# A change to a kernel

A Trainium2 kernel in Tile. Each change is traced through the code before it is run; then its result is given, and at the end why.

## The inputs

From the reference program:

~~~python
D_MODEL = 1024
BATCH = 1
SEQ = 256
DEPTH = 2
DEC_BATCH = 1
DEC_SEQ = 1024
PAST_LEN = 256
GRID_W = 64
N_HEADS = 8
N_KV = 2
HEAD_DIM = 64
GQA_G = N_HEADS // N_KV
ATT_W = N_HEADS * HEAD_DIM
KV_W = N_KV * HEAD_DIM
WINDOW = 128
BLOCK = 128
ROPE_BASE = 10000.0
LRU_W = 512
LRU_BLOCKS = 8
LRU_BD = LRU_W // LRU_BLOCKS
LRU_CONV = 4
LRU_C = 8.0
FNET_GROUPS = 4
FNET_W = 512
FNET_GD = FNET_W // FNET_GROUPS
HY_W = 512
HY_ORDER = 2
HY_CONV = 3
HY_BANDS = 16
HY_EMB = 1 + 2 * HY_BANDS
HY_HID = 64
HY_FILT = 2 * HY_ORDER * HY_W
HY_DECAY_MIN = math.log(100.0) / 1.5
HY_DECAY_MAX = math.log(100.0) / 0.3
EVEN_IN = ATT_W + 2 * KV_W + 2 * LRU_W
EVEN_OUT = ATT_W + LRU_W
ODD_IN = FNET_W + (HY_ORDER + 1) * HY_W
ODD_OUT = FNET_W + HY_W
D_FF = 4 * D_MODEL
N_MOD = 6
N_EVEN = (DEPTH + 1) // 2
N_ODD = DEPTH // 2
EPS = 1e-6
NEG = -1e30
kernel_name = 'hybrid_diffusion_prefix_step'
~~~

The reference program's inputs, by name, type and shape:

~~~text
x_prompt: float32 [1, 256, 1024]
x_sample: float32 [1, 1024, 1024]
c: float32 [1, 1024]
cache_k: float32 [1, 1, 256, 2, 64]
cache_v: float32 [1, 1, 256, 2, 64]
state_lru: float32 [1, 1, 2, 512]
c_ctx: float32 [1024]
mod_w: float32 [2, 1024, 6144]
mod_b: float32 [2, 6144]
norm_mix: float32 [2, 1024]
norm_mlp: float32 [2, 1024]
norm_final: float32 [1024]
mlp_w1: float32 [2, 1024, 4096]
mlp_w2: float32 [2, 4096, 1024]
ev_w_in: float32 [1, 1024, 1792]
ev_w_out: float32 [1, 1024, 1024]
attn_sink: float32 [1, 8]
lru_conv_w: float32 [1, 4, 512]
lru_conv_b: float32 [1, 512]
lru_w_r: float32 [1, 2, 8, 64, 64]
lru_b_r: float32 [1, 2, 512]
lru_w_i: float32 [1, 2, 8, 64, 64]
lru_b_i: float32 [1, 2, 512]
lru_lambda: float32 [1, 2, 512]
od_w_in: float32 [1, 1024, 2048]
od_w_out: float32 [1, 1024, 1024]
hy_conv_w: float32 [1, 3, 1536]
hy_conv_b: float32 [1, 1536]
hy_w1: float32 [1, 33, 64]
hy_b1: float32 [1, 64]
hy_w2: float32 [1, 64, 64]
hy_b2: float32 [1, 64]
hy_w3: float32 [1, 64, 2048]
hy_freq: float32 [1, 2, 64]
hy_log_decay: float32 [1, 2048]
hy_bias: float32 [1, 2, 512]
~~~

## The kernel

This version passes the check below. Parts that the changes do not touch are left out, as marked.

~~~python
import contextlib
import math
import numpy as np
import concourse.bass as bass
from concourse import mybir
F32 = mybir.dt.float32
F32R = mybir.dt.float32r
AF = mybir.ActivationFunctionType
ALU = mybir.AluOpType
AX = mybir.AxisListType
PSUM = bass.MemoryType.PSUM
DRAM = bass.MemoryType.DRAM
D = 1024
LP = 256
LS = 1024
NT = LP + LS
KD = D // 128
CH = [(0, 256, 0), (256, 512, 1), (768, 512, 1)]
HC = [(0, 258), (258, 512), (770, 512)]
HW = 1282
SLOTS = 24
HSLOTS = 8
EPS = 1e-6
RC = math.sqrt(0.5)
MAGIC = 12582912.0
TWO_PI = 2.0 * math.pi
C1 = 6.28125
C2 = TWO_PI - C1
FWD = {0: 0, 4: 1, 1: 2, 2: 5, 3: 8}
INV = {0: 11, 4: 13, 1: 15, 2: 18, 3: 21}
NBLK = 24
def _hi(a):
    u = np.ascontiguousarray(a, dtype=np.float32).view(np.uint32).astype(np.uint64)
    u = (u + 0x7FF + ((u >> 12) & 1)) & 0xFFFFF000
    return u.astype(np.uint32).view(np.float32)
def _split(a):
    h = _hi(a.astype(np.float32))
    l = _hi((a - h.astype(np.float64)).astype(np.float32))
    return h, l
# ... lines 40 to 42 left out
    def ph(f0):
        return 2 * np.pi * b[:, None] * (f0 + 8 * f[None, :]) / 2048.0
# ... lines 45 to 74 left out
def _const_arrays():
# ... lines 76 to 113 left out
    c["rope"] = np.stack([np.tile(cs, (2, 1)), np.tile(sn, (2, 1))], axis=1).astype(np.float32)
# ... lines 115 to 126 left out
def _pack(i):
    def A(x):
        return np.asarray(x)
# ... lines 130 to 138 left out
    def tiles(w):
        K, M = w.shape
        return w.reshape(K // 128, 128, M // 128, 128).transpose(2, 1, 0, 3).reshape(M // 128, 128, K)
    o["w1"] = np.stack([tiles(w) for w in A(i["mlp_w1"])])
# ... lines 143 to 160 left out
    def cht(v):
        return v.reshape(v.shape[:-1] + (v.shape[-1] // 128, 128))
# ... lines 163 to 192 left out
def f(ap):
    return ap.bitcast(F32)
def build(tc, a, out, dbg=None):
    nc = tc.nc
    V, S, G, T = nc.vector, nc.scalar, nc.gpsimd, nc.tensor
    ld = nc.sync.dma_start
    dbg = dbg or {}
    root = contextlib.ExitStack()
    cp = root.enter_context(tc.tile_pool(name="cp", bufs=1))
    tp = root.enter_context(tc.tile_pool(name="tp", bufs=4))
    wp = root.enter_context(tc.tile_pool(name="wp", bufs=2))
    gp = root.enter_context(tc.tile_pool(name="gp", bufs=SLOTS))
    dp = root.enter_context(tc.tile_pool(name="dp", bufs=1, space=DRAM))
    psum = {}
    def open_banks(pairs=0):
        st = contextlib.ExitStack()
        psum["pairs"] = pairs
        psum["b"] = st.enter_context(tc.tile_pool(name="pb", bufs=pairs or 6, space=PSUM))
        if pairs < 4:
            psum["t"] = st.enter_context(tc.tile_pool(name="pt", bufs=2, space=PSUM))
        psum["st"] = st
    def slot(name, shape, dt=F32, tag="g"):
        return gp.tile(shape, dt, tag=tag, name=name, bufs=SLOTS if tag == "g" else HSLOTS)
    def tmp(name, shape=(128, 512)):
        return tp.tile(list(shape), F32, tag="t", name=name)
    def pbank():
        return psum["b"].tile([128, 2, 512], F32, tag="d", name="pd")
    def bank():
        if psum["pairs"]:
            return pbank()[:, 0]
        return psum["b"].tile([128, 512], F32, tag="b", name="pb")
    def tbank():
        return psum["t"].tile([128, 512], F32, tag="t", name="pt")
    def const(name, shape):
        t = cp.tile(shape, F32, name="c_" + name)
        ld(t, a[name])
        return t
# ... lines 230 to 244 left out
    ones = cp.tile([128, 128], F32, name="ones")
    G.memset(ones, 1.0)
    kscr = dp.tile([2, 5, 2, 128, 1024], F32, name="kscr")
    kscp = dp.tile([2, 2, 2, 128, 512], F32, name="kscp")
    xscr = dp.tile([8, 128, NT], F32, name="xscr")
    bscr = dp.tile([2, 8, 128], F32, name="bscr")
    qscr = dp.tile([4, 128, NT], F32, name="qscr")
    lscr = dp.tile([4, 2, 128, 1283], F32, name="lscr")
    xmid = dp.tile([8, 128, NT], F32, name="xmid")
    uscr = dp.tile([7, 8, 128, 2, NT // 2], F32, name="uscr")
    yscr = dp.tile([8, 128, NT], F32, name="yscr")
    fscr = dp.tile([128, 10, 512], F32, name="fscr")
    x1scr = dp.tile([128, 10, 512], F32, name="x1scr")
    x2scr = dp.tile([4, 128, NT], F32, name="x2scr")
    def sub(eng, o, x, y):
        eng.tensor_tensor(o, x, y, ALU.subtract)
    def split(src, hi, lo, eng=None):
        S.copy(hi, src)
        sub(eng or V, lo, src, f(hi))
    def mm3(ps, seq):
        n = len(seq) * 3
        i = 0
        for (wh, wl), (mh, ml) in seq:
            for w, m in ((wh, mh), (wh, ml), (wl, mh)):
                T.matmul(ps, w, m, start=(i == 0), stop=(i == n - 1))
                i += 1
    WQ = 2
    GBP = (1, 1, 2, 1, 1)
    LDM = ld
    YM = 5
    st = cp.tile([128, 8, 32], F32, name="silu")
    mod = [[cp.tile([128, 8, 2], F32, name=f"mod{l}{i}") for i in range(6)] for l in range(2)]
    sg = cp.tile([128, 8, 2], F32, name="sg")
    G.memset(st, 0.0)
    S.activation(sg, cc, AF.Sigmoid)
    V.tensor_tensor(sg, sg, cc, ALU.mult)
    V.tensor_copy(st[:, :, 0:2], sg)
    def modulation_pe(i, bk=tbank, tags=("wr",)):
        mss = []
        for jj in range(2):
            ws = []
            for n in range(4):
                h, kk = divmod(n, 2)
                if len(tags) == 1:
                    w = slot("mw", [128, 4, 256], F32, "h")
                else:
                    w = wp.tile([128, 4, 256], F32, tag=tags[n % len(tags)], name="mw")
                (ld if len(tags) == 1 else LDM)(w.rearrange("p k c -> p (k c)"), a["mw"][4 * i + 2 * jj + h, kk])
                ws.append(w)
                if len(tags) == 1 or n == 3:
                    if n == 3 and len(tags) > 1:
                        yield
                    if len(tags) > 1 or n == 0:
                        ps = bk()
                    for m in (range(n, n + 1) if len(tags) == 1 else (3, 2, 1, 0)):
# ... lines 300 to 311 left out
        p2 = bk()
# ... lines 313 to 316 left out
    def modulation(l, which):
        for i in which:
            for hf in range(2):
                acc = cp.tile([128, 2, 512], F32, tag="macc", name="macc")
# ... lines 321 to 335 left out
                yield
    def drain(g):
        for _ in g:
            pass
    def pull(g, n=1):
        for _ in range(n):
            next(g, None)
    def mkcoef(name, l, sc, gi):
        t = cp.tile([128, 8, 2], F32, name=name)
        V.tensor_scalar(t, mod[l][sc], 1.0, None, ALU.add)
        V.tensor_tensor(t, t, gn[:, gi].unsqueeze(2).to_broadcast([128, 8, 2]), ALU.mult)
        return t
    ntab = [0]
    def load_tab(cls, inv, where):
# ... lines 350 to 352 left out
        for i in range(nb):
            if where in "gh":
                t = slot("tab", [128, 2, 512], F32R, where)
            else:
                tag = ("wr", "wh", "wl")[i if where == "w" else ntab[0] % 3]
                ntab[0] += 1
                t = wp.tile([128, 2, 512], F32R, tag=tag, name="tab")
# ... lines 360 to 362 left out
    def sp2(src, name, eng=None, tag="g"):
        hi, lo = slot(name + "h", [128, 2, 512], F32R, tag), slot(name + "l", [128, 2, 512], F32R, tag)
        split(src, hi, lo, eng)
        return hi, lo
# ... lines 367 to 369 left out
            def tb(blk, c0):
                return tab[blk][:, 0, kt * 256 + c0:kt * 256 + c0 + 128], tab[blk][:, 1, kt * 256 + c0:kt * 256 + c0 + 128]
# ... lines 372 to 381 left out
    def s4(name, tag="g"):
        return slot(name, [128, 2, 512], F32, tag)
    rcol = cp.tile([128, 2, 2, 4], F32, name="rcol")
    hbias = const("hbias", [128, 8])
    def hidden(filler, fa):
        hw2, hv, ntn, hw1 = fsm[:, 0:128], fsm[:, 128:132], fsm[:, 132:152], fsm[0:33, 152:216]
        zt = zts
# ... lines 389 to 424 left out
    def filt_begin(n):
        o = Filt()
        o.n, o.E, o.O, o.acc, o.w, o.s, o.tab = n, {}, {}, [None, None], {}, {}, {}
        o.ed = s4("ed") if n else hld0
        if n:
            ld(o.ed, a["hld"][:, :, n].to_broadcast([128, 2, 512]))
        else:
            S.activation(o.ed, o.ed, AF.Exp)
        r = s4("w3r")
        ld(r, a["hw3"][:, :, n])
        o.w3r = r
        return o
# ... lines 437 to 451 left out
        o.E[q], o.O[q] = e, od
# ... lines 453 to 462 left out
    def filt_sq(o, q):
        L = 0 if q else 1
        for i, src in enumerate((o.E[q], o.O[q])):
            sq = s4("fsq")
            S.activation(sq, src, AF.Square)
            if o.acc[L] is None:
                o.acc[L] = sq
            else:
                (G if i and q % 2 == 0 else V).tensor_tensor(o.acc[L], o.acc[L], sq, ALU.add)
    def filt_stats(o):
# ... lines 473 to 479 left out
        w = tp.tile([128, 4, 8], F32, tag="fv", name="fv", bufs=1)
# ... lines 481 to 497 left out
        ld(bscr[n], br)
    def filt_out(dst, cls, tab, Ar, Ai, nr):
        for ri in range(2):
            kt = slot("kt", [128, nr, 512])
            for m in range(nr):
                ps = bank()
                fwd_mm(ps, cls, tab, Ar, Ai, ri, m)
                S.copy(kt[:, m, :], ps)
            ld(dst[ri], kt.rearrange("p a b -> p (a b)"))
    def filt_pre(o, odd):
        E = V if o.n else G
# ... lines 509 to 528 left out
    def filt_s(o, cls):
        r, i = o.inp[cls] if cls < 5 else ((o.O if cls == 9 else o.E)[0], None)
        o.s[cls] = (sp2(r, "ar", None, "h"), sp2(i, "ai", V if o.n else G, "h") if i is not None else None)
    def filt_k(o, cls, tc_):
        Ar, Ai = o.s.pop(cls)
        if tc_ not in o.tab:
            o.tab = {tc_: load_tab(tc_, False, "w")}
        tab = o.tab[tc_]
        if cls < 5:
            nr = 1 if cls in (0, 4) else 2
            filt_out(kscr[o.n, cls, :, :, 0:512 * nr], cls, tab, Ar, Ai, nr)
        else:
            filt_out(kscp[o.n, tc_ // 4], tc_, tab, Ar, None, 1)
    class Norm:
        pass
    def norm_begin(coef, shift):
        s = Norm()
        s.coef, s.shift, s.acc, s.x, s.h = coef, shift, None, {}, {}
        return s
    def norm_tile(s, k, x, defer=False):
        sq = slot("nsq", [128, NT], F32, "h" if defer else "g")
        S.activation(sq, x, AF.Square)
        if s.acc is None:
            s.acc = sq
        else:
            G.tensor_tensor(s.acc, s.acc, sq, ALU.add)
        s.x[k] = x
        if s.coef is not None and not defer:
            norm_h(s, k)
    def norm_h(s, k):
        x = s.x[k]
        hi, lo = slot(f"hh{k}", [128, HW], F32R), slot(f"hl{k}", [128, HW], F32R)
        for si, (c0, d0, n) in enumerate(((0, 0, 256), (256, 258, 1024))):
            S.activation(hi[:, d0:d0 + n], x[:, c0:c0 + n], AF.Copy, scale=s.coef[:, k, si:si + 1])
            V.scalar_tensor_tensor(lo[:, d0:d0 + n], x[:, c0:c0 + n], s.coef[:, k, si:si + 1], f(hi[:, d0:d0 + n]), ALU.mult, ALU.subtract)
        split(s.shift[:, k, :], hi[:, 256:258], lo[:, 256:258])
        s.h[k] = hi, lo
    def norm_end(s):
# ... lines 567 to 569 left out
        w = tp.tile([128, 3, 10], F32, tag="nv", name="nv", bufs=2)
# ... lines 571 to 578 left out
        R = cp.tile([128, NT], F32, tag="R", name="R")
        for c0, N, _ in CH:
# ... lines 581 to 588 left out
    def wload(src, n=1024):
        raw = wp.tile([128, 1024], F32, tag="wr", name="wr")[:, 0:n]
        ld(raw, src)
        hi = wp.tile([128, 1024], F32R, tag="wh", name="wh")[:, 0:n]
        lo = wp.tile([128, 1024], F32R, tag="wl", name="wl")[:, 0:n]
        split(raw, hi, lo)
        return hi, lo
# ... lines 596 to 609 left out
    NC = [(c0, N) for c0, N, _ in CH]
    def bvec(ps):
        b = tp.tile([128, 2], F32, tag="bv", name="bv", bufs=4)
        S.copy(b, ps[0][:, 256:258])
        return b
    def evac(ps, R, dst, bias=True):
        b = bvec(ps)
        for c, (c0, N, s) in enumerate(CH):
            V.tensor_tensor(dst(c0, N), ps[c][:, 0:N], R[:, c0:c0 + N], ALU.mult)
        S.activation(dst(0, 256), dst(0, 256), AF.Identity, bias=b[:, 0:1])
        S.activation(dst(256, 1024), dst(256, 1024), AF.Identity, bias=b[:, 1:2])
    def update(ps, gate, m, xold, xnew):
        for c, (c0, N, s) in enumerate(CH):
            V.scalar_tensor_tensor(xnew[:, c0:c0 + N], ps[c][:, 0:N], gate[:, m, s:s + 1],
                                   xold[:, c0:c0 + N], ALU.mult, ALU.add)
    NH = NT // 2
    HN = [(0, 256), (256, 384)]
    NQ = NH // 2
    def acc_part(s, m, x, c0, c1, sq, last):
        if m == 0:
            S.activation(s.acc[:, c0:c1], x[:, c0:c1], AF.Square)
        else:
            S.activation(sq, x[:, c0:c1], AF.Square)
            (V if last else G).tensor_tensor(s.acc[:, c0:c1], s.acc[:, c0:c1], sq, ALU.add)
    def rms_part(s, c0, c1, dg):
        nb = (c1 - c0) // 128
        ps = tbank()
        for t in range(nb):
            T.matmul(ps[:, t:t + 1], s.acc[:, c0 + 128 * t:c0 + 128 * t + 128], ones[:, 0:1], start=True, stop=True)
        w = tp.tile([128, 3, 10], F32, tag="nv", name="nv", bufs=2)
        v, r, q = [w[:, i, 0:nb] for i in range(3)]
# ... lines 641 to 649 left out
                        r.unsqueeze(2).to_broadcast([128, nb, 128]), ALU.mult)
        for z in range(0, c1 - c0, 384):
            n = min(384, c1 - c0 - z)
            p2 = bank()
            T.matmul(p2[:, 0:n], ones, dg[:, z:z + n], start=True, stop=True)
            S.copy(s.R[:, c0 + z:c0 + z + n], p2[:, 0:n])
    LO, HI = slice(0, NH), slice(NH, NT)
    PIECES = ((0, 256, 0), (256, NH, 1))
    def mlp_begin(s, xt):
        s.B = {n: [None] * 4 for n in ("11", "21", "T2", "T1", "T3", "22", "T4")}
        s.y = []
        def b_op(n, i, src, sh, tag="g"):
            t = slot(f"B{n}{i}", [128, 2, NH], F32R, tag)
            ps = ((0, NH, sh),) if not isinstance(sh, tuple) else tuple((p0, p1, sh[si]) for p0, p1, si in PIECES)
            for p0, p1, b_ in ps:
                if b_ is None:
                    S.copy(t[:, 0, p0:p1], src[:, p0:p1])
                else:
                    S.activation(t[:, 0, p0:p1], src[:, p0:p1], AF.Identity, bias=b_)
            for p0, p1, b_ in ps:
                if b_ is None:
                    r = V.tensor_tensor(t[:, 1, p0:p1], src[:, p0:p1], f(t[:, 0, p0:p1]), ALU.subtract)
                else:
                    r = V.scalar_tensor_tensor(t[:, 1, p0:p1], src[:, p0:p1], b_, f(t[:, 0, p0:p1]), ALU.add, ALU.subtract)
            s.B[n][i] = t
            return r
        s.b_op = b_op
        def pair(k):
            return s.shift[:, k, 0:1], s.shift[:, k, 1:2]
        s.pair = pair
        for k in range(8):
            y = xt[k]
            for c0, c1, si in PIECES:
                V.scalar_tensor_tensor(y[:, c0:c1], y[:, c0:c1], s.coef[:, k, si:si + 1], s.R[:, c0:c1], ALU.mult, ALU.mult)
            if k < 4:
                b_op("11", k, y[:, LO], pair(k), "h")
            yield
    def mlp(l, xt, s, filler, nxt, final=False):
        PRE = 2
        R, B, b_op, pair = s.R, s.B, s.b_op, s.pair
        lo, hi = LO, HI
        sh = tp.tile([128, 4, 4], F32, tag="sd", name="sd", bufs=1)
        t1s, t2s, t3s, t4s = [sh[:, i] for i in range(4)]
        V.tensor_tensor(t1s, s.shift[:, 0:4, 1], s.shift[:, 0:4, 0], ALU.subtract)
        V.tensor_tensor(t2s, s.shift[:, 4:8, 1], t1s, ALU.subtract)
        V.tensor_tensor(t3s, s.shift[:, 4:8, 1], s.shift[:, 0:4, 1], ALU.subtract)
        V.tensor_tensor(t4s, s.shift[:, 4:8, 0], t2s, ALU.subtract)
        def after(ins, n):
            return tc.issue_after(ins[-n].ins) if len(ins) >= n else contextlib.nullcontext()
        nw = [0]
        def wtile(src, eng=None):
            t = wp.tile([128, 2, 512], F32R, tag=("wh", "wl")[nw[0] % 2], name="wt")
            nw[0] += 1
            S.copy(t[:, 0], src)
            sub(eng or V, t[:, 1], src, f(t[:, 0]))
            return t
        def wraw(src):
            r = wp.tile([128, 1024], F32, tag="wr", name="wr")
            ld(r, src)
            return r[:, 0:512], r[:, 512:1024]
        def wset(a11, a12, a21, a22, full):
            if full:
                yield wtile(a11)
            s1 = tmp("s1")
            G.tensor_tensor(s1, a21, a22, ALU.add)
            sub(G, a21, a11, a21)
            sub(G, a11, s1, a11)
            yield wtile(s1)
            yield wtile(a11)
            if full:
                yield wtile(a12)
            yield wtile(a21)
            sub(G, a12, a12, a11)
            yield wtile(a12)
            yield wtile(a22)
        def wprep():
            for j in range(16):
                yield from wset(*wraw(a["w1"][l, 2 * j]), *wraw(a["w1"][l, 2 * j + 1]), j >= PRE)
        def product(n, w, onto=None):
            ps = pbank() if onto is None else onto
            for k in range(4):
                for pi, (wi, hi_) in enumerate(((0, 0), (0, 1), (1, 0))):
                    for c in range(2):
                        T.matmul(ps[:, c, 0:NQ], w[:, wi, 128 * k:128 * k + 128], B[n][k][:, hi_, NQ * c:NQ * c + NQ],
                                 start=(onto is None and k == 0 and pi == 0), stop=(k == 3 and pi == 2), skip_group_check=True)
            return ps
        def q2(ps):
            return ps[:, :, 0:NQ]
        def h1(t):
            return t[:, lo].rearrange("p (a b) -> p a b", a=2)
        def h2(t):
            return t[:, hi].rearrange("p (a b) -> p a b", a=2)
        UN = {n: i for i, n in enumerate(("11", "21", "T1", "T2", "T3", "22", "T4"))}
        def keep(n, j, src):
            ld(uscr[UN[n], j // 2, :, j % 2], src)
        def act2(dst, src):
            S.activation(dst, src, AF.Relu)
            S.activation(dst, dst, AF.Square)
        def first(j, u0, w):
            x = product("11", w)
            S.copy(h1(u0), q2(x))
            return x
        def second(j, u0, w):
            V.tensor_tensor(h1(u0), h1(u0), q2(product("21", w)), ALU.add)
            act2(u0[:, lo], u0[:, lo])
            keep("11", j, u0[:, lo])
        wpre = []
        for j in range(PRE):
            wpre.append([wtile(x) for x in wraw(a["w1"][l, 2 * j])])
        los = []
        for i in range(4):
            los.append(b_op("21", i, xt[i + 4][:, lo], pair(i + 4)))
        u0s = [slot("u0", [128, NT], F32, "h") for _ in range(PRE)]
        xs = []
        for j in range(PRE):
            xs.append(first(j, u0s[j], wpre[j][0]))
            pull(s.rms)
        for j in range(PRE):
            second(j, u0s[j], wpre[j][1])
        for i in range(4):
            if i % 2 == 0:
                t2 = slot("t2", [128, 2, NH], F32, "h")
            p, q, z = xt[i], xt[i + 4], t2[:, i % 2]
            E = G if i == 3 else V
            with after(los, 1):
                E.tensor_tensor(p[:, hi], p[:, hi], R[:, hi], ALU.mult)
                sub(E, p[:, lo], p[:, hi], p[:, lo])
                E.tensor_tensor(q[:, hi], q[:, hi], R[:, hi], ALU.mult)
            sub(V, z, q[:, hi], p[:, lo])
            b_op("T2", i, z, (t2s[:, i:i + 1], s.shift[:, i + 4, 1:2]))
            sub(G, q[:, lo], q[:, lo], z)
        for i in range(4):
            b_op("T1", i, xt[i][:, lo], (t1s[:, i:i + 1], None))
        for i in range(4):
            p, q = xt[i], xt[i + 4]
            sub(G, p[:, hi], q[:, hi], p[:, hi])
            b_op("T3", i, p[:, hi], t3s[:, i:i + 1])
        for i in range(4):
            q = xt[i + 4]
            b_op("22", i, q[:, hi], s.shift[:, i + 4, 1:2])
            b_op("T4", i, q[:, lo], (t4s[:, i:i + 1], None), "h" if i == 3 else "g")
        wg = wprep()
        queue = []
        def nextw():
            while len(queue) < 4:
                w = next(wg, None)
                if w is None:
                    break
                queue.append(w)
            return queue.pop(0)
        for j in range(16):
            u0 = u0s[j] if j < PRE else slot("u0", [128, NT], F32, "h")
            x = xs[j] if j < PRE else first(j, u0, nextw())
            u1 = slot("u1", [128, NT], F32, "gh"[j % 2])
            z = product("T1", nextw())
            S.copy(h2(u1), q2(z))
            product("T2", nextw(), x)
            S.copy(h2(u0), q2(x))
            if j >= PRE:
                second(j, u0, nextw())
            product("T3", nextw(), x)
            V.tensor_tensor(h2(u1), h2(u1), q2(x), ALU.add)
            V.scalar_tensor_tensor(u1[:, hi], u1[:, hi], 0.0, u1[:, hi], ALU.max, ALU.mult)
            keep("22", j, u1[:, hi])
            product("22", nextw(), z)
            V.tensor_tensor(h2(u0), h2(u0), q2(z), ALU.add)
            V.scalar_tensor_tensor(u0[:, hi], u0[:, hi], 0.0, u0[:, hi], ALU.max, ALU.mult)
            sub(V, u0[:, lo], u0[:, hi], u0[:, lo])
            keep("T1", j, u0[:, lo])
            sub(G, u0[:, hi], u1[:, hi], u0[:, hi])
            keep("T3", j, u0[:, hi])
            sub(V, u1[:, hi], u1[:, hi], u0[:, lo])
            keep("T2", j, u1[:, hi])
            product("T4", nextw(), x)
            act2(h1(u1), q2(x))
            keep("21", j, u1[:, lo])
            sub(G, u1[:, lo], u1[:, lo], u1[:, hi])
            keep("T4", j, u1[:, lo])
            pull(filler, 4)
        drain(filler)
        psum["st"].close()
        open_banks(4)
        xt = []
        for m in (0, 1, 2, 3, 4, 5, 6, 7):
            t = slot(f"xm{l}{m}", [128, NT])
            ld(t, xmid[m])
            xt.append(t)
        g = mod[l][5]
        A11, A12, A21, A22 = range(4)
        def block(kk, b, tag="wr"):
            if tag == "wr":
                t = wp.tile([128, 1024], F32, tag="wr", name="wr")
            else:
                t = slot("wq", [128, 1024])
            ld(t, a["w2"][l, kk, b])
            return t
        s2 = [None] * 8
        def weights(n, kk):
            if n == "11":
                return block(kk, A11)
            if n == "21":
                return block(kk, A12)
            if n == "T4":
                return block(kk, A22)
            if n == "T2":
                s2[kk] = slot("s2", [128, 1024])
                p, q, r = block(kk, A21), block(kk, A22), block(kk, A11, "g")
                G.tensor_tensor(s2[kk], p, q, ALU.add)
                sub(V, s2[kk], s2[kk], r)
                return s2[kk]
            if n == "T3":
                p, q = block(kk, A11), block(kk, A21, "g")
                sub(G, q, p, q)
                return q
            if n == "T1":
                p, q = block(kk, A21), block(kk, A22, "g")
                G.tensor_tensor(q, p, q, ALU.add)
                return q
            p = block(kk, A12)
            sub(G, p, p, s2[kk])
            return p
        def addto(m, ps, half):
            x = xt[m]
            if half:
                V.scalar_tensor_tensor(h2(x), q2(ps), g[:, m, 1:2], h2(x), ALU.mult, ALU.add)
                return
            for z, z0, z1, si in ((0, 0, 256, 0), (0, 256, NQ, 1), (1, 0, NQ, 1)):
                o = x[:, NQ * z + z0:NQ * z + z1]
                V.scalar_tensor_tensor(o, ps[:, z, z0:z1], g[:, m, si:si + 1], o, ALU.mult, ALU.add)
        fin = norm_begin(None, None)
        if final:
            fin.acc = slot("nacc", [128, NT])
            fin.R = cp.tile([128, NT], F32, tag="R", name="R")
        def ssq(m, c0, c1, first, eng):
            if first:
                S.activation(fin.acc[:, c0:c1], xt[m][:, c0:c1], AF.Square)
            else:
                sq = slot("nsq", [128, c1 - c0])
                S.activation(sq, xt[m][:, c0:c1], AF.Square)
                eng.tensor_tensor(fin.acc[:, c0:c1], fin.acc[:, c0:c1], sq, ALU.add)
        ps = [None] * 4
        for n in ("11", "T2", "T3", "T4", "21", "T1", "22"):
# ... lines 892 to 894 left out
            for kk in range(8):
# ... lines 896 to 900 left out
                w = [wp.tile([128, 2, 512], F32R, tag="w" + x, name="wt") for x in "hl"]
# ... lines 902 to 935 left out
    def even_in(s, R, filler):
# ... lines 937 to 952 left out
        S.activation(e, e, AF.Exp, scale=-1.0)
# ... lines 954 to 975 left out
        FW = slice(2, 1285)
        def T5(n, tag="g"):
            return slot(n, [128, W2], F32, tag)
        def pc(c0):
            return 2 + c0 if c0 == 0 else 5 + c0
        def pads(t):
            for z0, zn in ((0, 2), (258, 3), (1285, 1)):
                G.memset(t[:, z0:z0 + zn], 0.0)
# ... lines 984 to 1065 left out
        def roped(t):
            for s0 in (0, 512):
                c0 = 256 + s0
                q = t[:, c0:c0 + 512]
                r1, r2 = tmp("r1"), tmp("r2")
                V.stream_shuffle(r1, q, smask)
                G.tensor_tensor(r1, r1, rope[1][:, s0:s0 + 512], ALU.mult)
                V.tensor_tensor(r2, q, rope[0][:, s0:s0 + 512], ALU.mult)
                G.tensor_tensor(q, r1, r2, ALU.add)
        def qkv(i, dst):
            w = wload(a["evi"][8 + i])
            ps = proj(w, 0, 128, hs, HC)
            evac(ps, R, lambda c0, N: dst[:, c0:c0 + N])
        def lru_all():
            for j in range(4):
                xc = T5("xc", "h")
                ld(xc[:, FW], lscr[j, 0])
                def late(j=j):
                    g = T5("g", "h")
                    ld(g[:, FW], lscr[j, 1])
                    return g
                yield
                yield from stage_b(j, xc, late, tbank)
        la = lru_all()
        live = [False]
        def step():
            pull(filler, 3)
            if live[0]:
                pull(la, LSTEP)
# ... lines 1095 to 1128 left out
    LSTEP = 13
    LAG = 4
    OA = True
    QN = 4
    QE = V
    def prep(p, qs, tag="g", eng=None, pieces=1):
        q = slot("q", [128, NT])
        ld(q, qscr[p])
        qs += [slot(f"qs{h}", [128, NT], F32R, tag) for h in range(2)]
        yield
        n = NT // pieces
        for h in range(2):
            own, oth = slice(64 * h, 64 * h + 64), slice(64 - 64 * h, 128 - 64 * h)
            for c in range(0, NT, n):
                S.copy(qs[h][own, c:c + n], q[own, c:c + n])
                sub(eng or V, qs[h][oth, c:c + n], q[own, c:c + n], f(qs[h][own, c:c + n]))
                yield
# ... lines 1146 to 1168 left out
    def attention(vt, at, ps_s, ps_t):
        k2, c2, cvt, mask, sink, nsink, qs = at
        def info(qb):
            t0 = qb * 128
            if qb < 2:
                return t0, 0, 256, False
            return t0, max(256, t0 - 128), min(NT, t0 + 256), True
        def tps():
            return ps_t.tile([128, 512], F32, tag="t", name="tps")
        o = [None] * 4
        def mods():
            for i in (4, 3):
                for _ in modulation_pe(i, tps, ("wr", "wr", "wh", "wl")):
                    for _ in range(YM):
                        yield
        mods = mods()
        class Chain:
            def __init__(self, eng):
                self.eng, self.last = eng, None
            def __getattr__(self, name):
                fn = getattr(self.eng, name)
                def call(*args, **kw):
                    with (contextlib.nullcontext() if self.last is None else tc.issue_after(self.last)):
                        r = fn(*args, **kw)
                    self.last = r.ins
                    return r
                return call
        PE, VE, AC = Chain(T), Chain(V), Chain(S)
        def unit(qb, p, qs):
# ... lines 1198 to 1201 left out
            tn = tp.tile([128, 16], F32, tag="tn", name="tn", bufs=8)
            mx, negm, ls, rl = tn[:, 0:2], tn[:, 4:6], tn[:, 6:10].rearrange("p (h c) -> p h c", h=2), tn[:, 12:14]
            s = ps_s.tile([128, 3, 512], F32, tag="s", name="s").rearrange("p a b -> p (a b)")
            def mm(lhs, rhs, z0, z1, c0, i):
                m = min(z1, (z0 // 512 + 1) * 512)
                PE.matmul(s[:, z0:m], lhs, rhs[:, c0:c0 + m - z0], start=(i == 0), stop=(i == 1))
                if m < z1:
                    mm(lhs, rhs, m, z1, c0 + m - z0, i)
# ... lines 1210 to 1285 left out
    def out_proj(wsrc, ys, l, xload, s, order):
        xt = [slot(f"x{l}{m}", [128, NT]) for m in range(8)]
        s.acc = slot("nacc", [128, NT], F32, "h")
        s.R = cp.tile([128, NT], F32, tag="R", name="R")
        prep = iter(())
        for h in range(2):
            for m in range(8):
                x = xt[m]
                if h == 0:
                    ld(x, xload(m))
                w = wload(wsrc[m])
                ps = proj(w, 0, 128, ys, [(NH * h + c0, N) for c0, N in HN], order=order)
                for c, (c0, N) in enumerate(HN):
                    z = slice(NH * h + c0, NH * h + c0 + N)
                    si = 1 if h + c else 0
                    V.scalar_tensor_tensor(x[:, z], ps[c][:, 0:N], mod[l][2][:, m, si:si + 1], x[:, z], ALU.mult, ALU.add)
                ld(xmid[m, :, NH * h:NH * h + NH], x[:, NH * h:NH * h + NH])
                sq = slot("nsq", [128, 2, NH], F32, "h")
                acc_part(s, m, x, NH * h, NH * h + NH, sq[:, 0], m == 7)
                if h:
                    S.activation(x[:, HI], x[:, HI], AF.Copy, scale=s.coef[:, m, 1:2])
                    if m < 2:
                        pull(s.rms)
                    else:
                        if m == 2:
                            prep = mlp_begin(s, xt)
                        pull(prep)
            S.activation(tp.tile([128, 1], F32, tag="dmy", name="dmy", bufs=1), s.acc[:, NH * h:NH * h + 1], AF.Sqrt)
            s.rms = rms_part(s, NH * h, NH * h + NH, sq[:, 1])
        drain(prep)
        return xt
    def odd_in(s, R, vt, h0, filler):
        hs = s.h
        hys = cp.tile([128, 48], F32, name="hys")
        ld(hys, a["hys"])
        hy2 = cp.tile([128, 8, 2, 4], F32, name="hy2")
# ... lines 1322 to 1340 left out
                def pc(c0):
                    return 1 + c0 if c0 == 0 else 3 + c0
# ... lines 1343 to 1354 left out
                def pc(c0):
                    return c0
# ... lines 1357 to 1377 left out
    def hyena(n, vt, Y):
# ... lines 1379 to 1381 left out
        keep, acc, inp, spec, tabs = {}, {}, {}, {}, {}
# ... lines 1383 to 1400 left out
        def kprod(ps, m, P):
            kr, ki, k3 = kq.pop(0)
            t1, t2 = s4("kp1", "h"), s4("kp2", "h")
            xr, xi = ps
            V.tensor_tensor(t1[:, 0], xr, kr, ALU.mult)
            V.tensor_tensor(t1[:, 1], xi, ki, ALU.mult)
            V.tensor_tensor(t2[:, 0], xr, ki, ALU.mult)
            V.tensor_tensor(t2[:, 1], xi, k3, ALU.mult)
            G.tensor_tensor(t1[:, 0], t1[:, 0], t1[:, 1], ALU.subtract)
            G.tensor_tensor(t2[:, 0], t2[:, 0], t2[:, 1], ALU.add)
            split(t1[:, 0], P[0][:, m], P[1][:, m])
            split(t2[:, 0], P[2][:, m], P[3][:, m])
# ... lines 1413 to 1442 left out
        def B(cls, prompt=False):
# ... lines 1444 to 1447 left out
            if nr == 1:
                p2 = [slot(nm, [128, 2, 512], F32R) for nm in ("pr", "pi")]
                P = [p2[i // 2][:, i % 2].unsqueeze(1) for i in range(4)]
            else:
                P = [slot(nm, [128, 2, 512], F32R) for nm in ("prh", "prl", "pih", "pil")]
# ... lines 1453 to 1488 left out
        def cpy(d):
            return lambda b, ps: S.copy(d[:, b], ps)
        def pm(plus, minus, src):
            def e(b, ps):
                for o, op in ((minus, ALU.subtract), (plus, ALU.add))[::-1 if minus is src else 1]:
                    V.tensor_tensor(o[:, b], src[:, b], ps, op)
            return e
        def C(cls):
            tab = tabs["I", cls]
            P = spec.pop((cls, False))
# ... lines 1499 to 1527 left out
        def F(cls):
            tabs["F", cls] = load_tab(cls, False, "r")
        def I(cls):
            tabs["I", cls] = load_tab(cls, True, "r")
# ... lines 1532 to 1567 left out
    def gate0(Y):
        for q in range(5):
            gx = s4("gx")
            ld(gx, x1scr[:, 2 * q:2 * q + 2, :])
            (V if q % 2 else G).tensor_tensor(Y[q], Y[q], gx, ALU.mult)
    def gate1(Y):
        ys = [(slot(f"hyh{j}", [128, NT], F32R), slot(f"hyl{j}", [128, NT], F32R)) for j in range(4)]
        for q in range(5):
            gx = slot("gx", [128, 4, 256])
            ld(gx, x2scr[:, :, 256 * q:256 * q + 256].rearrange("c p t -> p c t"))
            (V if q % 2 else G).tensor_tensor(gx, Y[q].rearrange("p a (b t) -> p (a b) t", t=256), gx, ALU.mult)
            for ct in range(4):
                split(gx[:, ct, :], ys[ct][0][:, 256 * q:256 * q + 256], ys[ct][1][:, 256 * q:256 * q + 256])
        return ys
# ... lines 1582 to 1601 left out
        def fe_w(i):
            return fe[:, 0, 128 * i:128 * i + 128], fe[:, 1, 128 * i:128 * i + 128]
        def f1(ct):
            cs = slice(128 * ct, 128 * ct + 128)
            def sq(g, tb):
                return [((g[0][:, b, cs], g[1][:, b, cs]), (tb[:, 0, 256 * b:256 * b + 256], tb[:, 1, 256 * b:256 * b + 256])) for b in range(2)]
# ... lines 1608 to 1617 left out
            def ev(o, src, view=lambda z: z):
                S.copy(view(xh[:, o[0]:o[1]]), src)
                sub(V, view(xl[:, o[0]:o[1]]), src, view(f(xh[:, o[0]:o[1]])))
            def v2(z):
                return z.rearrange("p (c f) -> p c f", c=2)
# ... lines 1623 to 1643 left out
            def pm(dst_p, dst_m, uu, vv):
                V.tensor_tensor(dst_p, uu, vv, ALU.add)
                V.tensor_tensor(dst_m, uu, vv, ALU.subtract)
# ... lines 1647 to 1662 left out
    def split_all(src, nm):
        r = []
        for j in range(4):
            h, l = slot(f"{nm}h{j}", [128, NT], F32R), slot(f"{nm}l{j}", [128, NT], F32R)
            split(src[j], h, l, G if j % 2 else V)
            r.append((h, l))
        return r
    def dump(name, ts, cols=None):
        if name in dbg:
            for k, t in enumerate(ts):
                ld(dbg[name][k], t)
    with root:
        open_banks()
        def mods_pe():
            for i in (1, 0, 2):
                yield from modulation_pe(i)
# ... lines 1679 to 1684 left out
        def gen(o):
            for q in range(5):
                if q == 0 and o.n:
                    filt_w(o, 0, ntn)
                filt_m(o, q, hst)
                if q < 4 and o.n:
                    filt_w(o, q + 1, ntn)
                if q:
                    filt_sq(o, q - 1)
                yield
            filt_sq(o, 4)
            yield
        for _ in gen(fa):
# ... lines 1698 to 1703 left out
        def xnorm(n):
            for k in range(nk[0], nk[0] + n):
                x = slot("x0", [128, NT])
                ld(x, a["x"][k])
                norm_tile(n0, k, x)
            nk[0] += n
        def dft(o, fill):
            filt_s(o, 5)
            filt_s(o, 9)
            filt_pre(o, False)
            filt_k(o, 5, 0)
            filt_s(o, 0)
# ... lines 1716 to 1719 left out
            filt_s(o, 2)
            filt_pre(o, True)
            filt_k(o, 4, 4)
            fill(1)
# ... lines 1724 to 1731 left out
        def fa_fill(i):
            if i == 0:
                filt_stats(fa)
                S.activation(fb.ed, fb.ed, AF.Exp)
                fb.w3 = sp2(fb.w3r, "w3")
            pull(gb, GBP[i])
        def fb_fill(i):
            xnorm((1, 2, 2, 2, 1)[i])
            if i == 2:
                filt_stats(fb)
# ... lines 1742 to 1744 left out
        vt, at_ = even_in(n0, norm_end(n0), fill)
        drain(fill)
        psum["st"].close()
        with contextlib.ExitStack() as at:
            attention(vt, at_, *[at.enter_context(tc.tile_pool(name=f"pa{i}", bufs=2, space=PSUM)) for i in range(2)])
        open_banks(3)
        ys = [None] * 8
        for k in (4, 5, 6, 7, 0, 1, 2, 3):
            t = slot("yraw", [128, NT])
# ... lines 1754 to 1758 left out
        n1 = norm_begin(mkcoef("cf1", 0, 4, 2), mod[0][3])
        xt = out_proj(a["evo"], ys, 0, lambda m: a["x"][m], n1, [4, 5, 6, 7, 0, 1, 2, 3])
        dump("xm0", xt)
        n2 = norm_begin(None, None)
        n2.coef, n2.shift = cp.tile([128, 8, 2], F32, name="cf2"), mod[1][0]
        def fill2():
            yield from modulation(0, (5,))
            yield from modulation(1, (1, 0))
            V.tensor_scalar(n2.coef, mod[1][1], 1.0, None, ALU.add)
            V.tensor_tensor(n2.coef, n2.coef, gn[:, 1].unsqueeze(2).to_broadcast([128, 8, 2]), ALU.mult)
        xt = mlp(0, xt, n1, fill2(), n2)
        for m in range(8):
            ld(xscr[m], xt[m])
        dump("xl0", xt)
        vt, Y = [], []
        h0 = hyena(0, vt, Y)
        fill = modulation(1, (2, 4, 3, 5))
        odd_in(n2, norm_end(n2), vt, h0, fill)
        drain(fill)
        fn = fnet()
        pull(h0, 4)
        pull(fn)
        drain(h0)
        pull(fn)
        gate0(Y)
        Y1 = []
        h1 = hyena(1, Y, Y1)
        pull(fn)
        for _ in range(3):
            pull(h1)
            pull(fn)
        drain(fn)
        drain(h1)
        Y = Y1
        ysf = []
        for k in range(4):
            t = slot("yraw", [128, NT])
            ld(t, yscr[k])
            ysf.append((slot(f"fyh{k}", [128, NT], F32R), slot(f"fyl{k}", [128, NT], F32R)))
            split(t, *ysf[k], G if k % 2 else V)
        ysh = gate1(Y)
        dump("yh", [f(t[0]) for t in ysh])
        dump("yf", [f(t[0]) for t in ysf])
        n3 = norm_begin(mkcoef("cf3", 1, 4, 3), mod[1][3])
        psum["st"].close()
        open_banks(3)
        xt = out_proj(a["odo"], ysf + ysh, 1, lambda m: xscr[m], n3, None)
        dump("xm1", xt)
        mlp(1, xt, n3, iter(()), None, True)
        psum["st"].close()
_OUTS = {
    "y": (8, 128, NT),
# ... lines 1811 to 1814 left out
def kernel(**inputs):
    import concourse.bacc as _bacc
    import concourse.tile as _tile
    from concourse.bass_utils import run_bass_kernel_spmd as _run
    arrs = dict(_pack(inputs))
    arrs.update(_const_arrays())
    nc = _bacc.Bacc("TRN2", target_bir_lowering=False, num_devices=1)
    arrays, a, out = {}, {}, {}
    for name, v in arrs.items():
        v = np.ascontiguousarray(v, dtype=np.float32)
        arrays[f"in_{name}_dram"] = v
        a[name] = nc.dram_tensor(f"in_{name}_dram", v.shape, F32, kind="ExternalInput").ap()
    for name, shape in _OUTS.items():
        out[name] = nc.dram_tensor(f"out_{name}_dram", shape, F32, kind="ExternalOutput").ap()
    with _tile.TileContext(nc, schedule_with_timeline_sim=True) as tc:
        build(tc, a, out)
    r = _run(nc, [arrays], core_ids=[0]).results[0]
# ... lines 1832 to 1838 left out
~~~

## The check

Each version is built for the chip and then run in the instruction-level simulator with its race detector on. The run must end, and the outputs must be finite and agree with the reference within bounds. A version can fail by a data race, a semaphore race, a deadlock, NaN or inf, wrong values, a read of memory that it has not written, or a refusal by the build. The simulator fills memory that was never written with NaN and refuses most reads of bytes that still belong to an earlier tile. Tile gives a tile its slot at its first write; tiles of one tag take their slots in the order in which the code first writes them, while other ready work may be reordered; a deadlock over slots is found when the kernel is built.

## Change 1, to the kernel above

~~~diff
--- before.py
+++ after.py
@@ -222,6 +222,8 @@
             return pbank()[:, 0]
         return psum["b"].tile([128, 512], F32, tag="b", name="pb")
     def tbank():
+        if psum["pairs"] == 4:
+            return pbank()[:, 0]
         return psum["t"].tile([128, 512], F32, tag="t", name="pt")
     def const(name, shape):
         t = cp.tile(shape, F32, name="c_" + name)
@@ -251,6 +253,7 @@
     qscr = dp.tile([4, 128, NT], F32, name="qscr")
     lscr = dp.tile([4, 2, 128, 1283], F32, name="lscr")
     xmid = dp.tile([8, 128, NT], F32, name="xmid")
+    pscr = dp.tile([4, 128, NT // 2], F32, name="pscr")
     uscr = dp.tile([7, 8, 128, 2, NT // 2], F32, name="uscr")
     yscr = dp.tile([8, 128, NT], F32, name="yscr")
     fscr = dp.tile([128, 10, 512], F32, name="fscr")
@@ -650,7 +653,7 @@
                         r.unsqueeze(2).to_broadcast([128, nb, 128]), ALU.mult)
         for z in range(0, c1 - c0, 384):
             n = min(384, c1 - c0 - z)
-            p2 = bank()
+            p2 = tbank()
             T.matmul(p2[:, 0:n], ones, dg[:, z:z + n], start=True, stop=True)
             S.copy(s.R[:, c0 + z:c0 + z + n], p2[:, 0:n])
     LO, HI = slice(0, NH), slice(NH, NT)
@@ -685,7 +688,7 @@
                 b_op("11", k, y[:, LO], pair(k), "h")
             yield
     def mlp(l, xt, s, filler, nxt, final=False):
-        PRE = 2
+        PRE = 4
         R, B, b_op, pair = s.R, s.B, s.b_op, s.pair
         lo, hi = LO, HI
         sh = tp.tile([128, 4, 4], F32, tag="sd", name="sd", bufs=1)
@@ -694,8 +697,6 @@
         V.tensor_tensor(t2s, s.shift[:, 4:8, 1], t1s, ALU.subtract)
         V.tensor_tensor(t3s, s.shift[:, 4:8, 1], s.shift[:, 0:4, 1], ALU.subtract)
         V.tensor_tensor(t4s, s.shift[:, 4:8, 0], t2s, ALU.subtract)
-        def after(ins, n):
-            return tc.issue_after(ins[-n].ins) if len(ins) >= n else contextlib.nullcontext()
         nw = [0]
         def wtile(src, eng=None):
             t = wp.tile([128, 2, 512], F32R, tag=("wh", "wl")[nw[0] % 2], name="wt")
@@ -703,10 +704,28 @@
             S.copy(t[:, 0], src)
             sub(eng or V, t[:, 1], src, f(t[:, 0]))
             return t
-        def wraw(src):
-            r = wp.tile([128, 1024], F32, tag="wr", name="wr")
+        def wraw(src, tag="wr"):
+            r = wp.tile([128, 1024], F32, tag="wr", name="wr") if tag == "wr" else slot("wg", [128, 1024])
             ld(r, src)
             return r[:, 0:512], r[:, 512:1024]
+        def wpair():
+            ab = []
+            for j in range(2):
+                tag = ("wr", "g")[j]
+                ab.append(wraw(a["w1"][l, 2 * j], tag) + wraw(a["w1"][l, 2 * j + 1], tag))
+            for q in range(5):
+                for a11, a12, a21, a22 in ab:
+                    if q == 0:
+                        s1 = tmp("s1")
+                        G.tensor_tensor(s1, a21, a22, ALU.add)
+                        sub(G, a21, a11, a21)
+                        sub(G, a11, s1, a11)
+                        yield wtile(s1)
+                    elif q == 3:
+                        sub(G, a12, a12, a11)
+                        yield wtile(a12)
+                    else:
+                        yield wtile((a11, a11, a21, None, a22)[q])
         def wset(a11, a12, a21, a22, full):
             if full:
                 yield wtile(a11)
@@ -723,7 +742,8 @@
             yield wtile(a12)
             yield wtile(a22)
         def wprep():
-            for j in range(16):
+            yield from wpair()
+            for j in range(2, 16):
                 yield from wset(*wraw(a["w1"][l, 2 * j]), *wraw(a["w1"][l, 2 * j + 1]), j >= PRE)
         def product(n, w, onto=None):
             ps = pbank() if onto is None else onto
@@ -753,36 +773,51 @@
             V.tensor_tensor(h1(u0), h1(u0), q2(product("21", w)), ALU.add)
             act2(u0[:, lo], u0[:, lo])
             keep("11", j, u0[:, lo])
-        wpre = []
-        for j in range(PRE):
-            wpre.append([wtile(x) for x in wraw(a["w1"][l, 2 * j])])
-        los = []
+        def wpre(j):
+            return [wtile(x) for x in wraw(a["w1"][l, 2 * j])]
+        def pre_first(j):
+            w = wpre(j)
+            u = slot("up", [128, NT])
+            x = product("11", w[0])
+            S.copy(h2(u), q2(x))
+            ld(pscr[j], u[:, hi])
+            return w, u, x
+        def pre_second(j, w, u, x):
+            product("21", w[1], x)
+            act2(h1(u), q2(x))
+            keep("11", j, u[:, lo])
+        w0 = [wpre(j) for j in range(2)]
         for i in range(4):
-            los.append(b_op("21", i, xt[i + 4][:, lo], pair(i + 4)))
-        u0s = [slot("u0", [128, NT], F32, "h") for _ in range(PRE)]
+            b_op("21", i, xt[i + 4][:, lo], pair(i + 4))
+        u0s = [slot("u0", [128, NT], F32, "h") for _ in range(2)]
         xs = []
-        for j in range(PRE):
-            xs.append(first(j, u0s[j], wpre[j][0]))
-            pull(s.rms)
-        for j in range(PRE):
-            second(j, u0s[j], wpre[j][1])
+        for j in range(2):
+            xs.append(first(j, u0s[j], w0[j][0]))
+            if j == 0:
+                pull(s.rms)
+        second(0, u0s[0], w0[0][1])
+        second(1, u0s[1], w0[1][1])
+        drain(s.rms)
+        p2 = pre_first(2)
+        p3 = pre_first(3)
+        for i in range(4):
+            p = xt[i]
+            V.tensor_tensor(p[:, hi], p[:, hi], R[:, hi], ALU.mult)
+            sub(V, p[:, lo], p[:, hi], p[:, lo])
+            b_op("T1", i, p[:, lo], (t1s[:, i:i + 1], None))
+        pre_second(2, *p2)
+        pre_second(3, *p3)
         for i in range(4):
             if i % 2 == 0:
                 t2 = slot("t2", [128, 2, NH], F32, "h")
             p, q, z = xt[i], xt[i + 4], t2[:, i % 2]
-            E = G if i == 3 else V
-            with after(los, 1):
-                E.tensor_tensor(p[:, hi], p[:, hi], R[:, hi], ALU.mult)
-                sub(E, p[:, lo], p[:, hi], p[:, lo])
-                E.tensor_tensor(q[:, hi], q[:, hi], R[:, hi], ALU.mult)
+            V.tensor_tensor(q[:, hi], q[:, hi], R[:, hi], ALU.mult)
             sub(V, z, q[:, hi], p[:, lo])
             b_op("T2", i, z, (t2s[:, i:i + 1], s.shift[:, i + 4, 1:2]))
-            sub(G, q[:, lo], q[:, lo], z)
-        for i in range(4):
-            b_op("T1", i, xt[i][:, lo], (t1s[:, i:i + 1], None))
+            sub(V, q[:, lo], q[:, lo], z)
         for i in range(4):
             p, q = xt[i], xt[i + 4]
-            sub(G, p[:, hi], q[:, hi], p[:, hi])
+            sub(V, p[:, hi], q[:, hi], p[:, hi])
             b_op("T3", i, p[:, hi], t3s[:, i:i + 1])
         for i in range(4):
             q = xt[i + 4]
@@ -797,38 +832,71 @@
                     break
                 queue.append(w)
             return queue.pop(0)
-        for j in range(16):
-            u0 = u0s[j] if j < PRE else slot("u0", [128, NT], F32, "h")
-            x = xs[j] if j < PRE else first(j, u0, nextw())
+        def c22(j, u0, u1, add):
+            if u0 is not None:
+                V.tensor_tensor(u1[:, hi], u1[:, hi], u0[:, hi], ALU.add)
+            V.tensor_tensor(h2(u1), h2(u1), q2(add), ALU.add)
+            V.scalar_tensor_tensor(u1[:, hi], u1[:, hi], 0.0, u1[:, hi], ALU.max, ALU.mult)
+            keep("22", j, u1[:, hi])
+        def c12(j, u0, u1, z, dst):
+            V.tensor_tensor(dst.rearrange("p (a b) -> p a b", a=2), h2(u0), q2(z), ALU.add)
+            V.scalar_tensor_tensor(dst, dst, 0.0, dst, ALU.max, ALU.mult)
+            sub(V, u0[:, lo], dst, u0[:, lo])
+            keep("T1", j, u0[:, lo])
+            sub(G, dst, u1[:, hi], dst)
+            keep("T3", j, dst)
+            sub(V, u1[:, hi], u1[:, hi], u0[:, lo])
+            keep("T2", j, u1[:, hi])
+        def c21(j, dst, u1):
+            keep("21", j, dst)
+            sub(G, dst, dst, u1[:, hi])
+            keep("T4", j, dst)
+        def group(js, u0, u1, x, pre):
+            z = [product("T1", nextw()) for _ in js]
+            for i, j in enumerate(js):
+                S.copy(h2(u1[i]), q2(z[i]))
+            for i, j in enumerate(js):
+                product("T2", nextw(), x[i])
+                S.copy(h2(u0[i]), q2(x[i]))
+                if not pre:
+                    second(j, u0[i], nextw())
+            for i, j in enumerate(js):
+                product("T3", nextw(), x[i])
+                c22(j, None, u1[i], x[i])
+            for i, j in enumerate(js):
+                product("22", nextw(), z[i])
+                c12(j, u0[i], u1[i], z[i], u0[i][:, hi])
+            for i, j in enumerate(js):
+                product("T4", nextw(), x[i])
+                act2(h1(u1[i]), q2(x[i]))
+                c21(j, u1[i][:, lo], u1[i])
+        group((0, 1), u0s, [slot("u1", [128, NT], F32, "gh"[j]) for j in range(2)], xs, True)
+        pull(filler, 8)
+        for j in range(2, PRE):
+            u0 = slot("u0", [128, NT], F32, "h")
+            ld(u0[:, lo], uscr[UN["11"], j // 2, :, j % 2])
+            ld(u0[:, hi], pscr[j])
             u1 = slot("u1", [128, NT], F32, "gh"[j % 2])
             z = product("T1", nextw())
             S.copy(h2(u1), q2(z))
-            product("T2", nextw(), x)
-            S.copy(h2(u0), q2(x))
-            if j >= PRE:
-                second(j, u0, nextw())
-            product("T3", nextw(), x)
-            V.tensor_tensor(h2(u1), h2(u1), q2(x), ALU.add)
-            V.scalar_tensor_tensor(u1[:, hi], u1[:, hi], 0.0, u1[:, hi], ALU.max, ALU.mult)
-            keep("22", j, u1[:, hi])
+            x = product("T2", nextw())
+            V.tensor_tensor(h2(u0), h2(u0), q2(x), ALU.add)
+            x = product("T3", nextw())
+            c22(j, u0, u1, x)
             product("22", nextw(), z)
-            V.tensor_tensor(h2(u0), h2(u0), q2(z), ALU.add)
+            c12(j, u0, u1, z, u1[:, lo])
+            product("T4", nextw(), x)
+            V.tensor_tensor(h2(u0), h2(u0), q2(x), ALU.add)
             V.scalar_tensor_tensor(u0[:, hi], u0[:, hi], 0.0, u0[:, hi], ALU.max, ALU.mult)
-            sub(V, u0[:, lo], u0[:, hi], u0[:, lo])
-            keep("T1", j, u0[:, lo])
-            sub(G, u0[:, hi], u1[:, hi], u0[:, hi])
-            keep("T3", j, u0[:, hi])
-            sub(V, u1[:, hi], u1[:, hi], u0[:, lo])
-            keep("T2", j, u1[:, hi])
-            product("T4", nextw(), x)
-            act2(h1(u1), q2(x))
-            keep("21", j, u1[:, lo])
-            sub(G, u1[:, lo], u1[:, lo], u1[:, hi])
-            keep("T4", j, u1[:, lo])
+            c21(j, u0[:, hi], u1)
+            pull(filler, 4)
+        for j in range(PRE, 16):
+            u0 = slot("u0", [128, NT], F32, "h")
+            u1 = slot("u1", [128, NT], F32, "gh"[j % 2])
+            x = first(j, u0, nextw())
+            group((j,), [u0], [u1], [x], False)
             pull(filler, 4)
         drain(filler)
-        psum["st"].close()
-        open_banks(4)
         xt = []
         for m in (0, 1, 2, 3, 4, 5, 6, 7):
             t = slot(f"xm{l}{m}", [128, NT])
@@ -1747,7 +1815,7 @@
         psum["st"].close()
         with contextlib.ExitStack() as at:
             attention(vt, at_, *[at.enter_context(tc.tile_pool(name=f"pa{i}", bufs=2, space=PSUM)) for i in range(2)])
-        open_banks(3)
+        open_banks(4)
         ys = [None] * 8
         for k in (4, 5, 6, 7, 0, 1, 2, 3):
             t = slot("yraw", [128, NT])
@@ -1801,7 +1869,7 @@
         dump("yf", [f(t[0]) for t in ysf])
         n3 = norm_begin(mkcoef("cf3", 1, 4, 3), mod[1][3])
         psum["st"].close()
-        open_banks(3)
+        open_banks(4)
         xt = out_proj(a["odo"], ysf + ysh, 1, lambda m: xscr[m], n3, None)
         dump("xm1", xt)
         mlp(1, xt, n3, iter(()), None, True)
~~~

### Trace

1. Hunks in order.
- `tbank()` returns `pbank()[:, 0]` when `psum["pairs"] == 4`: PSUM tag "d", four pairs of banks.
- New DRAM tile `pscr [4, 128, 640]`.
- `rms_part`: `p2` comes from `tbank()`.
- `PRE` 2 -> 4; `after` removed.
- `wraw` gains a tag; the alternative is `slot("wg", [128, 1024])`, SBUF tag "g". New `wpair()` feeds blocks j = 0, 1; `wprep` starts with it.
- `wpre`, `pre_first`, `pre_second` with `slot("up", [128, NT])`, tag "g"; T1 operands are built before T2; several G operations go to V.
- Main loop: `group` for (0, 1), a separate loop for j = 2, 3, `group((j,))` for 4..15.
- The close and `open_banks(4)` inside `mlp` go; both callers open 4 pairs before `out_proj`.

2. PSUM space. `open_banks(4)` makes pool "pb" with bufs=4 of `[128, 2, 512]` fp32, two banks each: 8 banks of 2 KiB, and `if pairs < 4` skips "pt". The attention pools exit their `with` first in layer 0, and `psum["st"].close()` precedes in layer 1. With pairs 4, `tbank` never reaches a stale `psum["t"]`. This fits.

3. Pair slots in `mlp`. Order of first writes: x0; the statistics tile from `pull(s.rms)` (the yields of `rms_part` are partly left out); x1; the tile of `second(0`; that of `second(1`; then the two `p2` tiles of the 640-wide drain (384 + 256); then the x of `pre_first(2)` and `pre_first(3)`. Held: x0, x1, and the latter two: 4 of 4. `pre_second` writes onto the given x (`product("21", w[1], x)`) and needs no new pair, so two pairs free after `act2`. `z = [product("T1", nextw()) for _ in js]` takes those two. No cycle from PSUM.

4. Arithmetic for j = 2, 3. `pre_first` saves P11 to `pscr[j]`; `pre_second` gives relu²(P11 + P21) and `keep("11", ...)`. The loop reloads both, forms P11 + T2 in u0 hi, and `c22(j, u0, u1, x)` gives T1 + (P11 + T2) + T3, as the old chain on one pair of banks did. `c12` with `dst = u1[:, lo]` leaves u0 hi alone, since only `dst` and `u0[:, lo]` are written. T4 onto x makes T3 + T4, then u0 hi + x is the old total. Every operand is written before its read, and the DRAM reads follow the `ld` writes of the same tiles. Values agree.

5. Order of weights. `wpair` yields per q for j0, j1: s1, a11, a21, a12, a22, matching `group` over two blocks: T1, T1, T2, T2, T3, T3, 22, 22, T4, T4. For j = 2, 3, `j >= PRE` is false, giving five tiles T1, T2, T3, 22, T4. For j = 4 the seven tiles are 11, T1, T2, 21, T3, 22, T4, as `first` then `group` with `second` after T2 consume them. This matches.

6. Tag "wh"/"wl", two slots each. `w0` fills all four; `pre_first(2)` needs those of j = 0, read by `first(0)` and `second(0)`, earlier in the code. `pre_first(3)` likewise for j = 1. The prefetch of four by `nextw` waits on `pre_second`, also earlier. No wait points at something later.

7. Tag "h", 8 slots. At entry: four "11" operands, `nacc`, the last `nsq`, then two u0: 8. `pull(s.rms)` ends `nacc` and `drain(s.rms)` ends `nsq`; two `t2` take these. `B["T4"][3]` takes the first `t2` once read, u1 of j = 1 the second. For j = 2, u0 takes the u0 of j = 0. It holds.

8. Tag "g", 24 slots, up to the operands. x tiles: 8. "21": 4, total 12. `up` for j = 2, 3: 14. T1: 18. T2: 22. T3 needs 4 more: two remaining, plus the two `up` slots, which `pre_second` ends with `keep`; total 24 with the `up` tiles gone. Does anything in `pre_second` need a later "g" tile? It needs only its own weights, "21" and x, so it closes.

9. Continuing "g". xt[0..3] end with T3. `22_0`, `T4_0`, `22_1`, `T4_1` take their slots. xt[4] ends after `T4_0` is built and gives `22_2`; xt[5] gives `T4_2`; xt[6] gives `22_3`; `T4_3` goes to "h". One slot, that of xt[7], remains. Is the count right from the other side? Operands are 7 names × 4 = 28; "11" puts four in "h", T4 one. So 28 − 5 = 23 in "g", and 24 − 23 = 1.

10. When do those 23 end? Each of T1, T2, T3, 22, T4 is a moving operand for every j from 0 to 15, and "21" is read by `second` for j = 4..15. None is dead before the last blocks. The printed passing code then takes just one more "g" tile at a time (u1 of even j), 24 in all.

11. What does `wpair` take? `tag = ("wr", "g")[j]`: for j = 1, `wraw(a["w1"][l, 2 * j], tag) + wraw(a["w1"][l, 2 * j + 1], tag)` makes two `wg` tiles in "g", call them A (a11, a12) and B (a21, a22). It first runs at the first `nextw()` inside `group((0, 1), ...)`, after all operands are written. A takes the slot of xt[7]. B needs a 25th.

12. Can A end before B is written? A's first compute for j = 1 is `sub(G, a11, s1, a11)`, with `s1` from `G.tensor_tensor(s1, a21, a22, ALU.add)`, which reads B. A's last use is at q = 3, `sub(G, a12, a12, a11)`. So A waits for B.

13. Can an operand end instead? That needs products up to j = 15. `z` for j = 1 needs `wtile(s1)` built from B, and later weights follow in tags "wh"/"wl", whose tiles are first written in code order behind that one. With two slots per tag, the stream cannot pass the j = 1 s1 tile. So every holder waits for B's data, and B waits for a holder.

14. Could reordering of ready work give B a slot? First writes within "g" keep code order, so B follows all 23 operands and A on any schedule. u1 of j = 0, also "g", comes after B and frees nothing. The cycle has no schedule that avoids it.

15. Remaining places. `V` adds and subtracts have at most one PSUM input (`q2(x)`, `q2(z)`); `c22` with `u0` reads SBUF only in its first add. The moved G work reads SBUF. `pscr[j]` is 128 × 640, as is `u[:, hi]`. The end of `mlp` and `modulation` are partly left out; nothing there comes before the cycle in slot order.

16. Forecast: the values and the PSUM sharing trace clean. The fault is certain and independent of timing: 23 live operands plus two `wg` tiles ask for 25 slots of tag "g", which has 24. Since a deadlock over slots is found when the kernel is built, that should be the first failure, in layer 0's `mlp`.

Verdict before the run: it deadlocks (chance of passing: 4 in 100).

### Result

The version deadlocked.

~~~text
DeadlockException: Deadlock detected!
Tile wg_7039 (needed by I-7040, InstDMACopy from kernel.py::709) is waiting for a slot of tag 'g' of pool 'gp' (bufs=24); all of that tag's slots are held by B210_6642, B211_6647, B212_6652, B213_6657, B220_6999, B221_7007, B222_7015, B223_7023, BT10_6869, BT11_6876, BT12_6883, BT13_6890, BT20_6952, BT21_6960, BT22_6969, BT23_6977, BT30_6984, BT31_6988, BT32_6992, BT33_6996, BT40_7002, BT41_7010, BT42_7018, wg_7037.
Tile wr_7472 (needed by I-7473, InstDMACopy from kernel.py::709) is waiting for a slot of tag 'wr' (without tag= or offset=, a tile's tag is its name) of pool 'wp' (bufs=2); all of that tag's slots are held by wr_7269, wr_7271.
If the tiles on a line above must be live at the same time, raise bufs= for their tag or give some of them another tag.
  line 1897, in kernel: with _tile.TileContext(nc, schedule_with_timeline_sim=True) as tc:
~~~

## Trying a fix

Steps 11 and 12 found it: the line choosing `("wr", "g")[j]` puts `wg_7037` (A) in the last slot beside 23 operands, and `wg_7039` (B) finds none of 24. `wr_7269` and `wr_7271` show block 0 freeing "wr" meanwhile, so block 1 can use "wr".

~~~diff
--- before.py
+++ after.py
@@ -712,6 +712,5 @@
             ab = []
             for j in range(2):
-                tag = ("wr", "g")[j]
-                ab.append(wraw(a["w1"][l, 2 * j], tag) + wraw(a["w1"][l, 2 * j + 1], tag))
+                ab.append(wraw(a["w1"][l, 2 * j]) + wraw(a["w1"][l, 2 * j + 1]))
             for q in range(5):
                 for a11, a12, a21, a22 in ab:
~~~

No raw block takes a "g" slot, so u1 of j = 0 gets the 24th. The risk is a new cycle on the two "wr" slots. Block 0's five weight tiles all use "wh"; its fifth needs only T3 of j = 0, which needs nothing of j = 1. Block 1 then loads, using "wl". No storage is added. Left-out lines and a fault hidden further on remain the doubt. Chance of passing: 83 in 100.

The patched version passed the check.

The pass confirms that the slot cycle is gone and that two "wr" slots serve both blocks; the patch, not run on a chip, cures the fault for the check. It gives up part of the overlap: `wtile(s1)` of j = 1 needs its second raw tile, which takes the "wr" slot of block 0's a21 and a22, so it now follows block 0's `wtile(a22)` and hence T3 of j = 0. The `slot("wg", ...)` branch in `wraw` is now dead and could go.

## Why change 1 failed

The check states the deciding rule: tiles of one tag are first written in code order, so a later tile cannot lend its slot to an earlier one that waits. Before the change every raw block of `w1` came through tag "wr", and while the operands lived the printed lines of the main loop asked tag "g" for only one tile at a time, u1 of even j.

On a chip. The build stops while the instructions are being ordered, so no program exists and nothing reaches a chip.

The trace in hindsight. The forecast of a deadlock was right, and steps 9 to 11 and the conclusion of step 12 decided it.

Step 13 is partly false: "the stream cannot pass the j = 1 s1 tile". Eight `wtile` calls precede `wpair`, so all j = 0 tiles fall in "wh" and all j = 1 tiles in "wl". Only "wl" stalls at once, and the "wh" tiles of j = 0 may go on. The patched version rests on this. The operands still could not end, since j = 1 and later blocks need "wl".



Step 4's "only `dst` and `u0[:, lo]` are written" is false, since `c12` also writes `u1[:, hi]`; u0 hi is still left alone, so the values agree.

Step 12 names the wrong first and last use of A: `sub(G, a21, a11, a21)` reads a11 earlier, and the `wtile(a12)` after the q = 3 subtraction reads A last. Both need B's data, so its conclusion stands.

To carry over. When a change puts further tiles into a tag that long-lived tiles fill, count the tiles still live at the first write of the new ones and the new ones needed together. A sum above the tag's slots deadlocks where no holder can end before the waiting tile is written. Here 23 plus 2 exceeded 24, and loading the raw tiles through a tag whose slots an earlier block frees cured it.
